# A change to a kernel

A Trainium2 kernel in raw Bass. Each change is traced through the code before it is run; then its result is given, and at the end why.

## The inputs

From the reference program:

~~~python
D_MODEL = 1024
BATCH = 1
SEQ = 512
DEPTH = 2
HEAD_DIM = 64
FOX_HEADS = 8
DIFF_HEADS = 4
DIFF_VDIM = 2 * HEAD_DIM
Q_BLOCK = 128
ROPE_THETA = 10000.0
FOX_W = FOX_HEADS * HEAD_DIM
DIFF_QK_W = DIFF_HEADS * 2 * HEAD_DIM
DIFF_V_W = DIFF_HEADS * DIFF_VDIM
ATTN_IN_W = 3 * FOX_W + FOX_HEADS + 2 * DIFF_QK_W + DIFF_V_W
ATTN_CAT_W = FOX_W + DIFF_V_W
SSM_D_INNER = 2 * D_MODEL
SSM_HEAD_DIM = 64
SSM_HEADS = SSM_D_INNER // SSM_HEAD_DIM
SSM_GROUPS = 8
SSM_STATE = 128
SSM_CONV = 4
SSM_CHUNK = 128
SSM_CONV_DIM = SSM_D_INNER + 2 * SSM_GROUPS * SSM_STATE
SSM_IN_W = SSM_D_INNER + SSM_CONV_DIM + SSM_HEADS
D_FF = ((-(-8 * D_MODEL // 3)) + 255) // 256 * 256
NORM_EPS = 1e-6
GATED_NORM_EPS = 1e-5
N_ATTN_LAYERS = (DEPTH + 1) // 2
N_SSM_LAYERS = DEPTH // 2
kernel_name = "fox_diff_mamba2_hybrid_trunk"
_drawn_inputs = setup_inputs
def setup_inputs(seed: int = 0) -> dict:
    key = jax.random.key(seed)
    k = jax.random.split(key, 20)
    nrm = jax.random.normal
    f32 = jnp.float32
    NA, NM = N_ATTN_LAYERS, N_SSM_LAYERS
    dt0 = jnp.exp(jax.random.uniform(k[11], (NM, SSM_HEADS), f32, math.log(1e-3), math.log(1e-1)))
    return {
        "x": nrm(k[0], (BATCH, SEQ, D_MODEL), f32),
        "norm_mix": 1.0 + 0.02 * nrm(k[1], (DEPTH, D_MODEL), f32),
        "norm_ffn": 1.0 + 0.02 * nrm(k[2], (DEPTH, D_MODEL), f32),
        "attn_w_in": nrm(k[3], (NA, D_MODEL, ATTN_IN_W), f32) * D_MODEL ** -0.5,
        "attn_b_forget": jax.random.uniform(k[4], (NA, FOX_HEADS), f32, 1.0, 4.0),
        "attn_w_out": nrm(k[5], (NA, ATTN_CAT_W, D_MODEL), f32) * ATTN_CAT_W ** -0.5,
        "diff_lambda": 0.1 * nrm(k[6], (NA, 4, HEAD_DIM), f32),
        "diff_subln": 1.0 + 0.02 * nrm(k[7], (NA, DIFF_VDIM), f32),
        "ssm_w_in": nrm(k[8], (NM, D_MODEL, SSM_IN_W), f32) * D_MODEL ** -0.5,
        "ssm_conv_w": nrm(k[9], (NM, SSM_CONV, SSM_CONV_DIM), f32) * SSM_CONV ** -0.5,
        "ssm_conv_b": 0.02 * nrm(k[10], (NM, SSM_CONV_DIM), f32),
        "ssm_dt_bias": dt0 + jnp.log(-jnp.expm1(-dt0)),
        "ssm_a_log": jnp.log(jax.random.uniform(k[12], (NM, SSM_HEADS), f32, 1.0, 16.0)),
        "ssm_d": 1.0 + 0.02 * nrm(k[13], (NM, SSM_HEADS), f32),
        "ssm_norm": 1.0 + 0.02 * nrm(k[14], (NM, SSM_D_INNER), f32),
        "ssm_w_out": nrm(k[15], (NM, SSM_D_INNER, D_MODEL), f32) * SSM_D_INNER ** -0.5,
        "ffn_w_gate": nrm(k[16], (DEPTH, D_MODEL, D_FF), f32) * D_MODEL ** -0.5,
        "ffn_w_up": nrm(k[17], (DEPTH, D_MODEL, D_FF), f32) * D_MODEL ** -0.5,
        "ffn_w_down": nrm(k[18], (DEPTH, D_FF, D_MODEL), f32) * D_FF ** -0.5,
        "final_norm": 1.0 + 0.02 * nrm(k[19], (D_MODEL,), f32),
    }
def setup_inputs(seed=0):
    import zlib
    import numpy as np
    out = dict(_drawn_inputs(seed))
    spreads = {}
    factors = {'norm_ffn': 2.866,
     'diff_subln': 3.948,
     'ssm_conv_b': 3.219,
     'ssm_d': 6.618,
     'ssm_norm': 4.337,
     'final_norm': 2.839}
    for name, (base, spread) in spreads.items():
        noise = np.random.default_rng([zlib.crc32(name.encode()), seed]).standard_normal(out[name].shape)
        drawn = base * np.exp(spread * noise) if base else spread * noise
        out[name] = __import__('jax').numpy.asarray(drawn.astype(out[name].dtype))
    for name, factor in factors.items():
        out[name] = (out[name] * factor).astype(out[name].dtype)
    return out
~~~

## The kernel

This version passes the check below. Parts that the changes do not touch are left out, as marked.

~~~python
from contextlib import ExitStack
import math
import numpy as np
import concourse.bass as bass
from concourse import mybir
F32 = mybir.dt.float32
F32R = mybir.dt.float32r
ALU = mybir.AluOpType
ACT = mybir.ActivationFunctionType
AX = mybir.AxisListType
P = 128
SEQ = 512
DM = 1024
KC = DM // P
NQB = SEQ // P
HD = 64
FOX_HEADS = 8
UNITS = 4
DFF = 2816
FC = DFF // P
DI = 2048
GROUPS = 8
HPG = 4
SSM_HEADS = 32
DOWN_CUT = (8, 8, 6)
EPS = 1e-6
GATED_EPS = 1e-5
LAM_INIT = 0.8 - 0.6 * math.exp(-0.3 * 0)
NEG = -1e30
GPW = 4 * 5 + 4
LOG1P_TERMS = 8
T_ATTN, G_ATTN = 0, 0
T_AO, G_AO = T_ATTN + 6 * UNITS, G_ATTN + 6 * UNITS
T_GU = [T_AO + KC, None]
G_GU = [G_AO + KC, None]
T_DN = [T_GU[0] + 2 * FC, None]
G_DN = [G_GU[0] + 2 * FC, None]
T_SSM, G_SSM = T_DN[0] + 3 * KC, G_DN[0] + KC
T_SO, G_SO = T_SSM + 6 * GROUPS, G_SSM + 6 * GROUPS
T_GU[1], G_GU[1] = T_SO + 2 * KC, G_SO + KC
T_DN[1], G_DN[1] = T_GU[1] + 2 * FC, G_GU[1] + 2 * FC
T_ALL = T_DN[1] + 3 * KC
PRE, RES_AO, RES_DN0, RES_SO, RES_DN1 = 0, KC, 2 * KC, 3 * KC, 4 * KC
def columns(t, c, width=SEQ):
    return t[:, c * width:(c + 1) * width] if isinstance(c, int) else t[:, bass.ds(c * width, width)]
def width_at(t, at, n):
    return t[:, at:at + n] if isinstance(at, int) else t[:, bass.ds(at, n)]
def trunk(nc, xT, w_ff, w_attn, w_ao, w_gu, w_dn, w_dt, w_ssm, w_so, ssm_heads, ssm_params, gains, fox_cols, rope, lam, subln, outT):
    with ExitStack() as ctx:
        sems = {}
        def S(name):
            if name not in sems:
                sems[name] = ctx.enter_context(nc.semaphore(name))
            return sems[name]
        def sb(name, shape, dt=F32, stack=ctx):
            return stack.enter_context(nc.sbuf_tensor(name, shape, dt))
        x = sb("x", [P, KC * SEQ])
        hT = [sb("hT_hi", [P, KC * SEQ], F32R), sb("hT_lo", [P, KC * SEQ], F32R)]
        raw = [sb(f"w_raw{r}", [P, KC * P]) for r in range(2)]
        w_hi = [sb(f"w_hi{r}", [P, KC * P], F32R) for r in range(2)]
        w_lo = [sb(f"w_lo{r}", [P, KC * P], F32R) for r in range(2)]
# ... lines 62 to 70 left out
        gp = sb("ssm_params_sb", [P, GROUPS * GPW])
# ... lines 72 to 155 left out
        acs_dram = nc.dram_tensor("acs_dram", [SSM_HEADS, SEQ], F32, kind="Internal").ap()
        rows_dram = nc.dram_tensor("rows_dram", [2 * FOX_HEADS, SEQ], F32, kind="Internal").ap()
        bank = [ctx.enter_context(nc.psum_tensor(f"bank{b}", [P, SEQ], F32)) for b in range(8)]
        GB = bank[0:2]
        SB = bank[2:4]
        TB = bank[4:6]
        OB = bank[6]
        XB = bank[7]
        OTHER = {"f": "d", "d": "f"}
# ... lines 165 to 173 left out
            def load(T, r, src, blocks=KC):
                sp.wait_ge(S("w_lo"), T + 1)
                sp.dma_start(raw[r][:, 0:blocks * P], src).then_inc(S(f"w_in{r}"), 16)
# ... lines 177 to 218 left out
        @block.gpsimd
        def _(pool):
            pool.nop().then_inc(S("w_lo"), 2)
            pool.memset(ident[:], 0.0).then_inc(S("c_set"), 1)
            pool.memset(ones[:], 1.0).then_inc(S("c_set"), 1)
            pool.memset(negmask[:], 0.0).then_inc(S("c_set"), 1)
            pool.wait_ge(S("c_set"), 3)
# ... lines 226 to 239 left out
            def lo_parts(start, end):
                with pool.Fori(start // 2, end // 2) as i:
                    for r in range(2):
                        pool.wait_ge(S("w_hi"), 2 * i + r + 1)
                        pool.tensor_tensor(w_lo[r][:], raw[r][:], w_hi[r][:].bitcast(F32), ALU.subtract)\
                            .then_inc(S("w_lo"), 1)
            lo_parts(0, T_DN[0])
            pool.wait_ge(S("dt_w_hi"), 1)
            pool.tensor_tensor(dt_w[2][:], dt_w[0][:], dt_w[1][:].bitcast(F32), ALU.subtract).then_inc(S("dt_w_lo"), 1)
            lo_parts(T_DN[0], T_ALL)
        @block.tensor
        def _(pe):
            def hilo(out, lhs, rhs, first, last, lcut, rcut):
                for n, (u, v) in enumerate(((0, 0), (0, 1), (1, 0))):
                    mm = pe.matmul(out, lcut(lhs[u]), rcut(rhs[v]), start=first and n == 0, stop=last and n == 2)
                return mm
            def wblocks(T, G, r, g, rhs, kcs, k0, n_all, rcut):
                if kcs[0] == 0:
                    pe.wait_ge(S("w_lo"), T + 3)
                    if k0 == 0:
                        pe.wait_ge(S("g_out"), G + 1)
                for kc in kcs:
                    mm = hilo(GB[g][:], (w_hi[r], w_lo[r]), rhs, k0 + kc == 0, k0 + kc == n_all - 1,
                              lambda t: t[:, kc * P:(kc + 1) * P], lambda t: rcut(t, k0 + kc))
                return mm
            chunk = columns
            def sum_squares(n):
                pe.wait_ge(S("sq_sum"), KC * (n + 1) + 1)
                pe.matmul(XB[:], ones[:], acc[:], start=True, stop=True).then_inc(S("ms"), 1)
            for name, credit in (("tile_done", 2), ("v_turned", 1), ("turned", 2), ("pv", 5), ("s", 9),
# ... lines 270 to 280 left out
            def gemm(k, u, c):
                j = c // 4 + 3 * (k == "d")
                T = T_ATTN + 6 * u + j
                mm = wblocks(T, T, j % 2, j % 2, hT, [2 * (c % 4), 2 * (c % 4) + 1], 0, KC, chunk)
                if c % 4 == 3:
                    mm.then_inc(S("tile_done"), 1)
# ... lines 287 to 378 left out
            with pe.Fori(0, KC // 2) as i:
                for j in range(2):
                    T, G = T_AO + 2 * i + j, G_AO + 2 * i + j
                    wblocks(T, G, j, j, yT, range(KC), 0, KC, chunk).then_inc(S("tile_done"), 1)
            sum_squares(1)
            def ffn(l, norm):
                with pe.Fori(0, FC) as i:
                    for j in range(2):
                        wblocks(T_GU[l] + 2 * i + j, G_GU[l] + 2 * i + j, j, j, hT, range(KC), 0, KC, chunk)\
                            .then_inc(S("tile_done"), 1)
                pe.wait_ge(S("act_lo"), FC * (l + 1))
                with pe.Fori(0, KC // 2) as i:
                    for j in range(6):
                        m, cut = j // 3, j % 3
                        wblocks(T_DN[l] + 6 * i + j, G_DN[l] + 2 * i + m, j % 2, m, act, range(DOWN_CUT[cut]),
                                sum(DOWN_CUT[:cut]), FC, chunk).then_inc(S("tile_done"), 1)
                sum_squares(norm)
            ffn(0, 2)
            CB, TR, STB, YD, YO, NX = SB[0], SB[1], TB[0], TB[1], OB, XB
            pe.wait_ge(S("dt_w_lo"), 1)
            for kc in range(KC):
                pe.wait_ge(S("h_lo"), 2 * KC + kc + 1)
                mm = hilo(CB[:], dt_w[1:3], hT, kc == 0, kc == KC - 1,
                          lambda t: t[:, kc * P:(kc + 1) * P], lambda t: columns(t, kc))
            mm.then_inc(S("dt_mm"), 1)
            def front(g, j):
                T = T_SSM + 6 * g + j
                wblocks(T, G_SSM + 6 * g + j, j % 2, j % 2, hT, range(KC), 0, KC, chunk)\
                    .then_inc(S("tile_done"), 1)
            def blk(t, c):
                return t[:, c * P:(c + 1) * P]
            def cb_and_turns(g):
                pe.wait_ge(S("bc_lo"), 2 * g + 3)
                pe.wait_ge(S("cb_masked"), g + 1)
                for c in range(NQB):
                    mm = hilo(blk(CB, c), bc[0], bc[1], True, True, lambda t: blk(t, c), lambda t: blk(t, c))
                mm.then_inc(S("cb"), 1)
                pe.wait_ge(S("y_sum"), 2 * g + 1)
                for b, src, n, name in ((TR, xs[0], 4, "x0_turned"), (YD, xs[1], 4, "x1_turned"),
                                        (YO, xs[2], 3, "b_turned")):
                    for c in range(n):
                        mm = pe.transpose(blk(b, c), blk(src, c), ident[:])
                    mm.then_inc(S(name), 1)
            def chunk_state(g, c):
                if c == 0:
                    pe.wait_ge(S("xd_lo"), g + 2)
                    pe.wait_ge(S("bt_lo"), g + 1)
                pe.wait_ge(S("state_out"), 3 * g + (3 if c == 2 else 1))
                hilo(STB[:, (c % 2) * 2 * P:(c % 2 + 1) * 2 * P], bt, xd, True, True,
                     lambda t: blk(t, c), lambda t: t[:, c, :]).then_inc(S("state_mm"), 1)
            def y_diag(g, t):
                if t == 0:
                    pe.wait_ge(S("xp_lo"), g + 1)
                else:
                    pe.wait_ge(S("y_sum"), 2 * g + 2)
                pe.wait_ge(S("m_lo"), HPG * g + 2 * t + 3)
                for c in range(NQB):
                    for r in range(2):
                        mm = hilo(blk(YD, c), xp[2 * t + r], mm_[r], r == 0, r == 1,
                                  lambda w: w[:, c, :], lambda w: blk(w, c))
                mm.then_inc(S("y_diag"), 1)
            def y_off(g, t):
                pe.wait_ge(S("prev_lo"), 3 * g + 3)
                for c in range(1, NQB):
                    mm = hilo(blk(YO, c), prev, bc[1], True, True,
                              lambda w: blk(w, 2 * (c - 1) + t), lambda w: blk(w, c))
                mm.then_inc(S("y_off"), 1)
            def group_ms(g):
                pe.wait_ge(S("g_sq"), 2 * g + 2)
                pe.wait_ge(S("g_ln"), g + 1)
                pe.matmul(NX[:], ones[:], sq[:], start=True, stop=False)
                pe.matmul(NX[:], ones[:], acc[:], start=False, stop=True).then_inc(S("g_ms"), 1)
            def ssm_section(back, ahead):
                def f(j):
                    if ahead is not None:
                        front(ahead, j)
                f(0)
                cb_and_turns(back)
                f(1)
                chunk_state(back, 0)
                chunk_state(back, 1)
                f(2)
                chunk_state(back, 2)
                y_diag(back, 0)
                f(3)
                y_off(back, 0)
                f(4)
                y_diag(back, 1)
                y_off(back, 1)
                f(5)
                group_ms(back)
            front(0, 0)
            front(0, 1)
            pe.wait_ge(S("acs"), 1)
            for c in range(NQB):
# ... lines 474 to 490 left out
                mm.then_inc(S("tile_done"), 1)
            def so(i, js):
                for j in js:
                    m, half = j // 2, j % 2
                    wblocks(T_SO + 4 * i + j, G_SO + 2 * i + m, half, m, gs, range(KC), half * KC, 2 * KC, chunk)\
                        .then_inc(S("tile_done"), 1)
            so(0, (2, 3))
            with pe.Fori(1, KC // 2) as i:
                so(i, range(4))
            sum_squares(3)
            ffn(1, 4)
        @block.scalar
        def _(act_e):
            def w_hi_part(T, half, r):
                act_e.wait_ge(S(f"w_in{r}"), 16 * (half + 1))
                act_e.wait_ge(S("tile_done"), T + 1)
                act_e.activation(w_hi[r][:], raw[r][:], ACT.Copy).then_inc(S("w_hi"), 1)
# ... lines 508 to 512 left out
            def apart():
                act_e.sem_inc(S("act_waited"), 1)
# ... lines 515 to 545 left out
            def exps(n, s):
                N = (s + 1) * P
# ... lines 548 to 552 left out
            def p_hi(k, n, s):
                N = (s + 1) * P
# ... lines 555 to 603 left out
                def w(j):
                    if proj:
                        jj = j0 + j + 2
                        w_hi_part(T0 + j + 2, T_ATTN // 2 + 3 * up + jj // 2, jj % 2)
                def qk(r):
                    if proj:
                        qk_hi(kp, up, np_, r, T0 + 1 + r)
# ... lines 611 to 656 left out
            def ffn(l, R, norm):
                with act_e.Fori(0, FC) as i:
                    w_hi_part(T_GU[l] + 2 * i + 2, T_GU[l] // 2 + i + 1, 0)
                    act_e.wait_ge(S("ffn_z"), FC * l + i + 1)
                    act_e.activation(ft[:], fz[:], ACT.Tanh).then_inc(S("ffn_tanh"), 1)
                    w_hi_part(T_GU[l] + 2 * i + 3, T_GU[l] // 2 + i + 1, 1)
                    act_e.wait_ge(S("ffn_act"), FC * l + i + 1)
                    apart()
                    act_e.activation(columns(act[0], i), fa[:], ACT.Copy).then_inc(S("act_hi"), 1)
                last = l == 1
                if l == 0:
                    act_e.wait_ge(S("dt_in"), 16)
                    copy_ = act_e.activation(dt_w[1][:], dt_w[0][:], ACT.Copy)
                    copy_.then_inc(S("dt_w_hi"), 1)
                def down(i, final):
                    for j in range(6):
                        T = T_DN[l] + 6 * i + j
                        if not (final and j >= 4):
                            w_hi_part(T + 2, T_DN[l] // 2 + 3 * i + j // 2 + 1, j % 2)
                        if j == 0:
                            act_e.wait_ge(S("rb"), norm)
                        if j % 3 == 2:
                            residual(T, R + 2 * i + j // 3, 2 * i + j // 3, norm, not last)
                with act_e.Fori(0, KC // 2 - last) as i:
                    down(i, False)
                if last:
                    down(KC // 2 - 1, True)
                inv_rms(norm)
            ffn(0, RES_DN0, 2)
            CB, TR, STB, YD, YO, NX = SB[0], SB[1], TB[0], TB[1], OB, XB
            def copy(out, in_):
                return act_e.activation(out, in_, ACT.Copy)
            def tanh(n, src, buf, ready, value):
                act_e.wait_ge(S(ready), value)
                act_e.wait_ge(S("silu"), n + 1)
                act_e.activation(tt[buf][:], src[:], ACT.Tanh).then_inc(S("tanh"), 1)
            def w(g, j):
                w_hi_part(T_SSM + 6 * g + j + 2, T_SSM // 2 + 3 * g + j // 2 + 1, j % 2)
            def conv_tanh(g, j):
                tanh(6 * g + j, xs[j], j % 2, "conv", 16 * g + 4 * j + 5)
            def bc_hi(g, j):
                act_e.wait_ge(S("silu"), 6 * g + j + 5)
                if j == 1:
                    act_e.wait_ge(S("y_off"), 2 * g + 2)
                copy(bc[j][0][:], xs[2 + j][:]).then_inc(S("bc_hi"), 1)
# ... lines 702 to 713 left out
            for j in range(3, 6):
                w(0, j)
            for j in range(4):
                conv_tanh(0, j)
            for j in range(2):
                bc_hi(0, j)
            def exp_rows(g):
                act_e.wait_ge(S("ab_in"), 16 * (g + 1))
                act_e.wait_ge(S("y_sum"), 2 * g + 1)
                for t in range(2):
                    for h in range(2):
                        half = slice(HD * h, HD * (h + 1))
                        last = act_e.activation(ea[t][half, :], ab[half, (2 * t + h) * SEQ:(2 * t + h + 1) * SEQ],
                                                ACT.Exp)
                last.then_inc(S("ea"), 1)
            def decay_exp(g, r):
                act_e.wait_ge(S("decay_arg"), HPG * g + r + 1)
                act_e.activation(ab[:, r * SEQ:(r + 1) * SEQ], ab[:, r * SEQ:(r + 1) * SEQ], ACT.Exp)\
                    .then_inc(S("decay"), 1)
            def xp_hi(g):
                act_e.wait_ge(S("x_dt"), g + 1)
                act_e.wait_ge(S("y_diag"), 2 * g + 1)
                for r in range(HPG):
                    half = slice(HD * (r % 2), HD * (r % 2 + 1))
                    last = copy(xp[r][0][:, :, half], xst[:, :, HD * r:HD * (r + 1)])
                last.then_inc(S("xp_hi"), 1)
            def m_hi(g, r):
                act_e.wait_ge(S("m"), HPG * g + r + 2)
                act_e.wait_ge(S("y_diag"), 2 * g + r // 2 + 1)
                copy(mm_[r % 2][0][:], ab[:, r * SEQ:(r + 1) * SEQ]).then_inc(S("m_hi"), 1)
            def prev_hi(g, c):
                act_e.wait_ge(S("state_out"), 3 * g + c + 2)
                if c == 0:
                    act_e.wait_ge(S("y_off"), 2 * g + 2)
                copy(prev[0][:, c * 2 * P:(c + 1) * 2 * P], state[c % 2][:]).then_inc(S("prev_hi"), 1)
            def g_square(g, t):
                act_e.wait_ge(S("gated"), 2 * g + t + 3)
                act_e.wait_ge(S("g_ms"), g + 1)
                apart()
                act_e.activation((sq, acc)[t][:], columns(gT, 2 * g + t), ACT.Square).then_inc(S("g_sq"), 1)
            def ssm_section(g, ahead):
                def wf(j):
                    if ahead is not None:
                        w(ahead, j)
                def tf(j):
                    if ahead is not None:
                        conv_tanh(ahead, j)
                wf(0)
                for t in range(2):
                    tanh(6 * g + 4 + t, zc[t], t, "g_out", G_SSM + 6 * g + 4 + t + 3)
                exp_rows(g)
                for r in range(2):
                    decay_exp(g, r)
                wf(1)
                act_e.wait_ge(S("b_turned"), g + 2)
                act_e.wait_ge(S("state_mm"), 3 * g + 1)
                copy(bt[0][:], YO[:, 0:3 * P]).then_inc(S("bt_hi"), 1)
                xp_hi(g)
                for r in range(2, 4):
                    decay_exp(g, r)
                m_hi(g, 0)
                m_hi(g, 1)
                act_e.wait_ge(S("x_decayed"), g + 1)
                copy(xd[0][:], xst[:, 0:3, :]).then_inc(S("xd_hi"), 1)
                wf(2)
                tf(0)
                prev_hi(g, 0)
                prev_hi(g, 1)
                prev_hi(g, 2)
                m_hi(g, 2)
                wf(3)
                m_hi(g, 3)
                tf(1)
                g_square(g, 0)
                wf(4)
                tf(2)
                g_square(g, 1)
                wf(5)
                tf(3)
                if ahead is not None:
                    bc_hi(ahead, 0)
                    bc_hi(ahead, 1)
                act_e.wait_ge(S("g_ms"), g + 2)
                act_e.wait_ge(S("g_norm"), 2 * g + 1)
                act_e.activation(rg[:], NX[:], ACT.Ln, bias=eps_c[:, 1:2], scale=1.0 / (2 * P)).then_inc(S("g_ln"), 1)
                act_e.wait_ge(S("g_ln"), g + 2)
                act_e.activation(rg[:], rg[:], ACT.Exp, scale=-0.5).then_inc(S("rg"), 1)
# ... lines 801 to 807 left out
            with act_e.Fori(0, KC // 2) as i:
                for j in range(4):
                    T = T_SO + 4 * i + j
# ... lines 811 to 818 left out
        def _(dve):
            made = [0]
            def link(ins):
                made[0] += 1
                ins.then_inc(S("dve_step"), 1)
                dve.wait_ge(S("dve_step"), made[0])
# ... lines 825 to 904 left out
            def p_lo(k, n, s):
                N = (s + 1) * P
# ... lines 907 to 912 left out
                dve.wait_ge(S("tile_done"), T + 3)
                dve.wait_ge(S("v_turned"), n + 1)
                dve.tensor_tensor(vt[:], bank_[:], rb[:], ALU.mult).then_inc(S("g_out"), 1)
# ... lines 916 to 927 left out
                dve.wait_ge(S("tile_done"), T + 3)
# ... lines 929 to 1017 left out
                dve.wait_ge(S("tile_done"), T + 3)
# ... lines 1019 to 1032 left out
                    dve.wait_ge(S("tile_done"), T + 3)
# ... lines 1034 to 1041 left out
                    dve.wait_ge(S("tile_done"), T + 4)
                    dve.tensor_tensor(fu[:], GB[1][:], rb[:], ALU.mult).then_inc(S("g_out"), 1)
# ... lines 1044 to 1059 left out
            CB, TR, STB, YD, YO, NX = SB[0], SB[1], TB[0], TB[1], OB, XB
            def u_out(g, j):
                dve.wait_ge(S("tile_done"), T_SSM + 6 * g + j + 3)
                if j < 4:
                    dve.wait_ge(S("conv"), 16 * g + 1)
                    dve.tensor_tensor(ub[j][:, 3:], GB[j % 2][:], rb[:], ALU.mult).then_inc(S("g_out"), 1)
                else:
                    dve.wait_ge(S("gated"), 2 * g + j - 3)
                    dve.scalar_tensor_tensor(out=zc[j - 4][:], in0=GB[j % 2][:], scalar=0.5, in1=rb[:],
                                             op0=ALU.mult, op1=ALU.mult).then_inc(S("g_out"), 1)
            def par(g, n):
                return columns(gp, g * GPW + n, 1)
            def conv(g, j):
                n = 16 * g + 4 * j
                dve.wait_ge(S("g_out"), G_SSM + 6 * g + j + 3)
                if j < 3:
                    dve.wait_ge(S("b_turned"), g + 1)
                else:
                    dve.wait_ge(S("bc_lo"), 2 * g + 1)
                dve.tensor_scalar(xs[j][:], ub[j][:, 3:], par(g, 5 * j + 3), par(g, 5 * j + 4), ALU.mult, ALU.add)\
                    .then_inc(S("conv"), 1)
                for k in range(3):
                    dve.wait_ge(S("conv"), n + k + 2)
                    dve.scalar_tensor_tensor(out=xs[j][:], in0=ub[j][:, k:k + SEQ], scalar=par(g, 5 * j + k),
                                             in1=xs[j][:], op0=ALU.mult, op1=ALU.add).then_inc(S("conv"), 1)
            def silu(n, t, par_):
                dve.wait_ge(S("tanh"), n + 1)
                dve.scalar_tensor_tensor(out=t[:], in0=tt[par_][:], scalar=1.0, in1=t[:], op0=ALU.add,
                                         op1=ALU.mult).then_inc(S("silu"), 1)
            def sub_lo(lo, src, hi, sem):
                return dve.tensor_tensor(lo, src, hi.bitcast(F32), ALU.subtract)
            def bc_lo(g, j):
                dve.wait_ge(S("bc_hi"), 2 * g + j + 1)
                dve.tensor_tensor(bc[j][1][:], xs[2 + j][:], bc[j][0][:].bitcast(F32), ALU.subtract)\
                    .then_inc(S("bc_lo"), 1)
            for name, credit in (("silu", 2), ("conv", 1), ("cb_masked", 1), ("y_sum", 1), ("state_out", 1),
                                 ("m_lo", 1), ("gated", 2), ("g_norm", 1), ("bc_lo", 1), ("m", 1)):
                dve.nop().then_inc(S(name), credit)
            link(dve.tensor_scalar(gp[:].rearrange("p (g n) -> p g n", n=GPW)[:, :, 0:20],
                                   gp[:].rearrange("p (g n) -> p g n", n=GPW)[:, :, 0:20], 0.5, None, ALU.mult))
# ... lines 1100 to 1132 left out
                silu(j, xs[j], j % 2)
            for j in range(2):
                bc_lo(0, j)
            dve.wait_ge(S("decays"), 2)
            def head_cols(t, g, t2, nchunks):
                at = HPG * g + 2 * t2
                v = t[:].rearrange("p (c h) -> p c h", h=SSM_HEADS)
                v = v[:, 0:nchunks, at:at + 2] if isinstance(at, int) else v[:, 0:nchunks, bass.ds(at, 2)]
                return v.unsqueeze(3).broadcast_to([P, nchunks, 2, HD])
            def decay_args(g, r):
                for c in range(NQB):
                    cut = ab[:, r * SEQ + c * P:r * SEQ + (c + 1) * P]
                    last = dve.tensor_scalar(cut, cut, width_at(nacs, c * SSM_HEADS + HPG * g + r, 1), 0.0,
                                             ALU.add, ALU.min)
                last.then_inc(S("decay_arg"), 1)
            def m_part(g, r):
                dve.wait_ge(S("decay"), HPG * g + r + 1)
                cut = ab[:, r * SEQ:(r + 1) * SEQ]
                dve.tensor_tensor(cut, cut, cbm[:], ALU.mult).then_inc(S("m"), 1)
            def m_lo(g, r):
                dve.wait_ge(S("m_hi"), HPG * g + r + 1)
                dve.tensor_tensor(mm_[r % 2][1][:], ab[:, r * SEQ:(r + 1) * SEQ], mm_[r % 2][0][:].bitcast(F32),
                                  ALU.subtract).then_inc(S("m_lo"), 1)
            def new_state(g, c):
                n = 3 * g + c
                dve.wait_ge(S("state_mm"), 3 * g + max(c, 1) + 2)
                dve.wait_ge(S("state_out"), n + 1)
                src = STB[:, (c % 2) * 2 * P:(c % 2 + 1) * 2 * P]
                if c == 0:
                    dve.tensor_copy(state[0][:], src).then_inc(S("state_out"), 1)
                    return
                if c == 2:
                    dve.wait_ge(S("prev_lo"), n - 1)
                for r in range(HPG):
                    cut = slice(HD * r, HD * (r + 1))
                    last = dve.scalar_tensor_tensor(
                        out=state[c % 2][:, cut], in0=state[(c + 1) % 2][:, cut],
                        scalar=width_at(cdT, c * SSM_HEADS + HPG * g + r, 1), in1=src[:, cut],
                        op0=ALU.mult, op1=ALU.add)
                last.then_inc(S("state_out"), 1)
            def prev_lo(g, c):
                dve.wait_ge(S("prev_hi"), 3 * g + c + 1)
                cut = slice(c * 2 * P, (c + 1) * 2 * P)
                dve.tensor_tensor(prev[1][:, cut], state[c % 2][:], prev[0][:, cut].bitcast(F32), ALU.subtract)\
                    .then_inc(S("prev_lo"), 1)
            def y_sum(g, t):
                y = columns(gT, 2 * g + t)
                y_late = width_at(gT, (2 * g + t) * SEQ + P, SEQ - P)
                dve.wait_ge(S("y_diag"), 2 * g + t + 2)
                dve.wait_ge(S("y_part"), 6 * g + 2)
                dve.tensor_tensor(y, y, YD[:], ALU.add).then_inc(S("y_part"), 1)
                dve.wait_ge(S("y_off"), 2 * g + t + 3)
                dve.wait_ge(S("ea"), g + 1)
                dve.tensor_tensor(ea[t][:, P:], YO[:, P:], ea[t][:, P:], ALU.mult).then_inc(S("y_part"), 1)
                dve.wait_ge(S("y_part"), 6 * g + 2 * t + 4)
                dve.tensor_tensor(y_late, y_late, ea[t][:, P:], ALU.add).then_inc(S("y_sum"), 1)
            def gate(g, t):
                dve.wait_ge(S("y_sum"), 2 * g + t + 2)
                dve.wait_ge(S("silu"), 6 * g + 8)
                y = columns(gT, 2 * g + t)
                dve.tensor_tensor(y, y, zc[t][:], ALU.mult).then_inc(S("gated"), 1)
            def ssm_section(g, ahead):
                def uf(j):
                    if ahead is not None:
                        u_out(ahead, j)
                def cf(j):
                    if ahead is not None:
                        conv(ahead, j)
                def sf(j):
                    if ahead is not None:
                        silu(6 * ahead + j, xs[j], j % 2)
                uf(0)
                dve.wait_ge(S("g_norm"), 2 * g + 1)
                for t in range(2):
                    dve.tensor_scalar(columns(gT, 2 * g + t), xs[t][:], par(g, 20 + t), None, ALU.mult).then_inc(S("y_part"), 1)
                for t in range(2):
                    silu(6 * g + 4 + t, zc[t], t)
                dve.wait_ge(S("ea"), g + 1)
                for r in range(HPG):
                    decay_args(g, r)
                dve.wait_ge(S("cb"), g + 1)
                dve.wait_ge(S("m"), HPG * g + 1)
                dve.tensor_tensor(cbm[:].rearrange("p (c l) -> p c l", l=P), CB[:].rearrange("p (c l) -> p c l", l=P),
                                  causal[:].unsqueeze(1).broadcast_to([P, NQB, P]), ALU.mult)\
                    .then_inc(S("cb_masked"), 1)
                dve.wait_ge(S("xd_lo"), g + 1)
# ... lines 1219 to 1239 left out
                    last = dve.tensor_tensor(cut, cut, head_cols(dsT, g, t, 3), ALU.mult)
                last.then_inc(S("x_decayed"), 1)
                uf(1)
                m_lo(g, 0)
                m_lo(g, 1)
                dve.wait_ge(S("xd_hi"), g + 1)
                dve.tensor_tensor(xd[1][:], xst[:, 0:3, :], xd[0][:].bitcast(F32), ALU.subtract)\
                    .then_inc(S("xd_lo"), 1)
                cf(0)
                m_part(g, 2)
                m_part(g, 3)
                uf(2)
                new_state(g, 0)
                new_state(g, 1)
                sf(0)
                prev_lo(g, 0)
                new_state(g, 2)
                cf(1)
                prev_lo(g, 1)
                prev_lo(g, 2)
                uf(3)
                m_lo(g, 2)
                m_lo(g, 3)
                y_sum(g, 0)
                gate(g, 0)
                sf(1)
                cf(2)
                uf(4)
                y_sum(g, 1)
                gate(g, 1)
                sf(2)
                uf(5)
                cf(3)
                sf(3)
                if ahead is not None:
                    bc_lo(ahead, 0)
                    bc_lo(ahead, 1)
                dve.wait_ge(S("rg"), g + 1)
                for t in range(2):
                    dve.scalar_tensor_tensor(out=columns(gT, 2 * g + t), in0=columns(gT, 2 * g + t), scalar=par(g, 22 + t),
                                             in1=rg[:], op0=ALU.mult, op1=ALU.mult).then_inc(S("g_norm"), 1)
            dve.nop().then_inc(S("xd_lo"), 1)
            with dve.Fori(0, GROUPS - 1) as g:
                ssm_section(g, g + 1)
            ssm_section(GROUPS - 1, None)
            dve.wait_ge(S("g_norm"), 2 * GROUPS + 1)
            with dve.Fori(0, 2 * GROUPS) as c:
                dve.wait_ge(S("gs_hi"), c + 1)
                dve.tensor_tensor(columns(gs[1], c), columns(gT, c), columns(gs[0], c).bitcast(F32), ALU.subtract)\
# ... lines 1289 to 1303 left out
def kernel(**inputs):
# ... lines 1305 to 1307 left out
    def tiles(w, starts, pad=P):
        K = w.shape[0]
        return [w[:, c:c + P].reshape(K // P, P, P).transpose(1, 0, 2).reshape(P, K) for c in starts]
    wi = a["attn_w_in"][0]
    FW = FOX_HEADS * HD
# ... lines 1313 to 1328 left out
    SP_ = a["ssm_w_in"][0]
# ... lines 1330 to 1357 left out
    aps = {k: nc.dram_tensor("in_" + k, v.shape, F32, kind="ExternalInput").ap() for k, v in arrays.items()}
    aps["outT"] = nc.dram_tensor("outT", (KC, P, SEQ), F32, kind="ExternalOutput").ap()
# ... lines 1360 to 1363 left out
~~~

## The check

Each version is built for the chip and then run in the instruction-level simulator with its race detector on. The run must end, and the outputs must be finite and agree with the reference within bounds. A version can fail by a data race, a semaphore race, a deadlock, NaN or inf, wrong values, a read of memory that it has not written, or a refusal by the build. The simulator fills memory that was never written with NaN and refuses most reads of bytes that still belong to an earlier tile.

## Change 1, to the kernel above

~~~diff
--- before.py
+++ after.py
@@ -219,6 +219,7 @@
         @block.gpsimd
         def _(pool):
             pool.nop().then_inc(S("w_lo"), 2)
+            pool.nop().then_inc(S("m_lo"), 1)
             pool.memset(ident[:], 0.0).then_inc(S("c_set"), 1)
             pool.memset(ones[:], 1.0).then_inc(S("c_set"), 1)
             pool.memset(negmask[:], 0.0).then_inc(S("c_set"), 1)
@@ -246,7 +247,32 @@
             lo_parts(0, T_DN[0])
             pool.wait_ge(S("dt_w_hi"), 1)
             pool.tensor_tensor(dt_w[2][:], dt_w[0][:], dt_w[1][:].bitcast(F32), ALU.subtract).then_inc(S("dt_w_lo"), 1)
-            lo_parts(T_DN[0], T_ALL)
+            lo_parts(T_DN[0], T_SSM + 8)
+            def ssm_section(g, ahead):
+                def w(j):
+                    if ahead is not None:
+                        T = T_SSM + 6 * ahead + j + 2
+                        pool.wait_ge(S("w_hi"), T + 1)
+                        pool.tensor_tensor(w_lo[j % 2][:], raw[j % 2][:], w_hi[j % 2][:].bitcast(F32), ALU.subtract)\
+                            .then_inc(S("w_lo"), 1)
+                def m_lo(r):
+                    pool.wait_ge(S("m_hi"), HPG * g + r + 1)
+                    pool.tensor_tensor(mm_[r % 2][1][:], ab[:, r * SEQ:(r + 1) * SEQ], mm_[r % 2][0][:].bitcast(F32),
+                                       ALU.subtract).then_inc(S("m_lo"), 1)
+                w(0)
+                m_lo(0)
+                m_lo(1)
+                w(1)
+                w(2)
+                m_lo(2)
+                m_lo(3)
+                w(3)
+                w(4)
+                w(5)
+            with pool.Fori(0, GROUPS - 1) as g:
+                ssm_section(g, g + 1)
+            ssm_section(GROUPS - 1, None)
+            lo_parts(T_SO + 2, T_ALL)
         @block.tensor
         def _(pe):
             def hilo(out, lhs, rhs, first, last, lcut, rcut):
@@ -263,6 +289,12 @@
                               lambda t: t[:, kc * P:(kc + 1) * P], lambda t: rcut(t, k0 + kc))
                 return mm
             chunk = columns
+            def first_tile(T, G, n):
+                for kc in range(KC):
+                    pe.wait_ge(S("h_lo"), KC * n + kc + 1)
+                    mm = wblocks(T, G, 0, 0, hT, [kc], 0, KC, chunk)
+                mm.then_inc(S("tile_done"), 1)
+                sum_squares(n)
             def sum_squares(n):
                 pe.wait_ge(S("sq_sum"), KC * (n + 1) + 1)
                 pe.matmul(XB[:], ones[:], acc[:], start=True, stop=True).then_inc(S("ms"), 1)
@@ -380,9 +412,10 @@
                 for j in range(2):
                     T, G = T_AO + 2 * i + j, G_AO + 2 * i + j
                     wblocks(T, G, j, j, yT, range(KC), 0, KC, chunk).then_inc(S("tile_done"), 1)
-            sum_squares(1)
             def ffn(l, norm):
-                with pe.Fori(0, FC) as i:
+                first_tile(T_GU[l], G_GU[l], norm - 1)
+                wblocks(T_GU[l] + 1, G_GU[l] + 1, 1, 1, hT, range(KC), 0, KC, chunk).then_inc(S("tile_done"), 1)
+                with pe.Fori(1, FC) as i:
                     for j in range(2):
                         wblocks(T_GU[l] + 2 * i + j, G_GU[l] + 2 * i + j, j, j, hT, range(KC), 0, KC, chunk)\
                             .then_inc(S("tile_done"), 1)
@@ -392,19 +425,21 @@
                         m, cut = j // 3, j % 3
                         wblocks(T_DN[l] + 6 * i + j, G_DN[l] + 2 * i + m, j % 2, m, act, range(DOWN_CUT[cut]),
                                 sum(DOWN_CUT[:cut]), FC, chunk).then_inc(S("tile_done"), 1)
-                sum_squares(norm)
             ffn(0, 2)
             CB, TR, STB, YD, YO, NX = SB[0], SB[1], TB[0], TB[1], OB, XB
+            first_tile(T_SSM, G_SSM, 2)
             pe.wait_ge(S("dt_w_lo"), 1)
             for kc in range(KC):
-                pe.wait_ge(S("h_lo"), 2 * KC + kc + 1)
                 mm = hilo(CB[:], dt_w[1:3], hT, kc == 0, kc == KC - 1,
                           lambda t: t[:, kc * P:(kc + 1) * P], lambda t: columns(t, kc))
             mm.then_inc(S("dt_mm"), 1)
-            def front(g, j):
+            def front(g, j, halves=(0, 1)):
                 T = T_SSM + 6 * g + j
-                wblocks(T, G_SSM + 6 * g + j, j % 2, j % 2, hT, range(KC), 0, KC, chunk)\
-                    .then_inc(S("tile_done"), 1)
+                for h in halves:
+                    mm = wblocks(T, G_SSM + 6 * g + j, j % 2, j % 2, hT, range(h * KC // 2, (h + 1) * KC // 2), 0, KC,
+                                 chunk)
+                if h == 1:
+                    mm.then_inc(S("tile_done"), 1)
             def blk(t, c):
                 return t[:, c * P:(c + 1) * P]
             def cb_and_turns(g):
@@ -449,25 +484,26 @@
                 pe.matmul(NX[:], ones[:], sq[:], start=True, stop=False)
                 pe.matmul(NX[:], ones[:], acc[:], start=False, stop=True).then_inc(S("g_ms"), 1)
             def ssm_section(back, ahead):
-                def f(j):
+                def f(j, halves=(0, 1)):
                     if ahead is not None:
-                        front(ahead, j)
+                        front(ahead, j, halves)
                 f(0)
                 cb_and_turns(back)
                 f(1)
+                f(2, (0,))
                 chunk_state(back, 0)
                 chunk_state(back, 1)
-                f(2)
+                f(2, (1,))
+                y_diag(back, 0)
+                f(3, (0,))
                 chunk_state(back, 2)
-                y_diag(back, 0)
-                f(3)
+                f(3, (1,))
                 y_off(back, 0)
                 f(4)
                 y_diag(back, 1)
                 y_off(back, 1)
                 f(5)
                 group_ms(back)
-            front(0, 0)
             front(0, 1)
             pe.wait_ge(S("acs"), 1)
             for c in range(NQB):
@@ -497,8 +533,8 @@
             so(0, (2, 3))
             with pe.Fori(1, KC // 2) as i:
                 so(i, range(4))
-            sum_squares(3)
             ffn(1, 4)
+            sum_squares(4)
         @block.scalar
         def _(act_e):
             def w_hi_part(T, half, r):
@@ -693,7 +729,15 @@
             def w(g, j):
                 w_hi_part(T_SSM + 6 * g + j + 2, T_SSM // 2 + 3 * g + j // 2 + 1, j % 2)
             def conv_tanh(g, j):
-                tanh(6 * g + j, xs[j], j % 2, "conv", 16 * g + 4 * j + 5)
+                tanh(6 * g + j, xs[j], j % 2, "conv", 12 * g + 3 * j + 4)
+            def z_tanh(g, t):
+                tanh(6 * g + 4 + t, zc[t], t, "g_out", G_SSM + 6 * g + 4 + t + 3)
+            def conv_first(g, j):
+                act_e.wait_ge(S("g_out"), G_SSM + 6 * g + j + 3)
+                act_e.wait_ge(S("b_turned"), g + 1)
+                apart()
+                act_e.activation(xs[j][:], ub[j][:, 3:], ACT.Identity, bias=columns(gp, g * GPW + 5 * j + 4, 1),
+                                 scale=columns(gp, g * GPW + 5 * j + 3, 1)).then_inc(S("conv_first"), 1)
             def bc_hi(g, j):
                 act_e.wait_ge(S("silu"), 6 * g + j + 5)
                 if j == 1:
@@ -714,9 +758,12 @@
             for j in range(3, 6):
                 w(0, j)
             for j in range(4):
+                conv_first(0, j)
                 conv_tanh(0, j)
             for j in range(2):
                 bc_hi(0, j)
+            for t in range(2):
+                z_tanh(0, t)
             def exp_rows(g):
                 act_e.wait_ge(S("ab_in"), 16 * (g + 1))
                 act_e.wait_ge(S("y_sum"), 2 * g + 1)
@@ -727,9 +774,12 @@
                                                 ACT.Exp)
                 last.then_inc(S("ea"), 1)
             def decay_exp(g, r):
-                act_e.wait_ge(S("decay_arg"), HPG * g + r + 1)
-                act_e.activation(ab[:, r * SEQ:(r + 1) * SEQ], ab[:, r * SEQ:(r + 1) * SEQ], ACT.Exp)\
-                    .then_inc(S("decay"), 1)
+                act_e.wait_ge(S("ea"), g + 1)
+                apart()
+                for c in range(NQB):
+                    cut = ab[:, r * SEQ + c * P:r * SEQ + (c + 1) * P]
+                    last = act_e.activation(cut, cut, ACT.Exp, bias=width_at(nacs, c * SSM_HEADS + HPG * g + r, 1))
+                last.then_inc(S("decay"), 1)
             def xp_hi(g):
                 act_e.wait_ge(S("x_dt"), g + 1)
                 act_e.wait_ge(S("y_diag"), 2 * g + 1)
@@ -758,43 +808,51 @@
                 def tf(j):
                     if ahead is not None:
                         conv_tanh(ahead, j)
+                def cf(j):
+                    if ahead is not None:
+                        conv_first(ahead, j)
+                exp_rows(g)
+                decay_exp(g, 0)
                 wf(0)
-                for t in range(2):
-                    tanh(6 * g + 4 + t, zc[t], t, "g_out", G_SSM + 6 * g + 4 + t + 3)
-                exp_rows(g)
-                for r in range(2):
-                    decay_exp(g, r)
-                wf(1)
+                decay_exp(g, 1)
                 act_e.wait_ge(S("b_turned"), g + 2)
                 act_e.wait_ge(S("state_mm"), 3 * g + 1)
                 copy(bt[0][:], YO[:, 0:3 * P]).then_inc(S("bt_hi"), 1)
                 xp_hi(g)
-                for r in range(2, 4):
-                    decay_exp(g, r)
                 m_hi(g, 0)
                 m_hi(g, 1)
+                cf(0)
                 act_e.wait_ge(S("x_decayed"), g + 1)
                 copy(xd[0][:], xst[:, 0:3, :]).then_inc(S("xd_hi"), 1)
-                wf(2)
+                wf(1)
+                cf(1)
+                decay_exp(g, 2)
+                decay_exp(g, 3)
                 tf(0)
                 prev_hi(g, 0)
                 prev_hi(g, 1)
+                wf(2)
+                m_hi(g, 2)
+                m_hi(g, 3)
+                cf(2)
+                tf(1)
                 prev_hi(g, 2)
-                m_hi(g, 2)
                 wf(3)
-                m_hi(g, 3)
-                tf(1)
+                cf(3)
+                tf(2)
                 g_square(g, 0)
+                if ahead is not None:
+                    bc_hi(ahead, 0)
+                tf(3)
                 wf(4)
-                tf(2)
+                if ahead is not None:
+                    bc_hi(ahead, 1)
+                    z_tanh(ahead, 0)
                 g_square(g, 1)
                 wf(5)
-                tf(3)
                 if ahead is not None:
-                    bc_hi(ahead, 0)
-                    bc_hi(ahead, 1)
+                    z_tanh(ahead, 1)
                 act_e.wait_ge(S("g_ms"), g + 2)
-                act_e.wait_ge(S("g_norm"), 2 * g + 1)
                 act_e.activation(rg[:], NX[:], ACT.Ln, bias=eps_c[:, 1:2], scale=1.0 / (2 * P)).then_inc(S("g_ln"), 1)
                 act_e.wait_ge(S("g_ln"), g + 2)
                 act_e.activation(rg[:], rg[:], ACT.Exp, scale=-0.5).then_inc(S("rg"), 1)
@@ -1061,7 +1119,7 @@
             def u_out(g, j):
                 dve.wait_ge(S("tile_done"), T_SSM + 6 * g + j + 3)
                 if j < 4:
-                    dve.wait_ge(S("conv"), 16 * g + 1)
+                    dve.wait_ge(S("conv"), 12 * g + 1)
                     dve.tensor_tensor(ub[j][:, 3:], GB[j % 2][:], rb[:], ALU.mult).then_inc(S("g_out"), 1)
                 else:
                     dve.wait_ge(S("gated"), 2 * g + j - 3)
@@ -1070,16 +1128,11 @@
             def par(g, n):
                 return columns(gp, g * GPW + n, 1)
             def conv(g, j):
-                n = 16 * g + 4 * j
-                dve.wait_ge(S("g_out"), G_SSM + 6 * g + j + 3)
-                if j < 3:
-                    dve.wait_ge(S("b_turned"), g + 1)
-                else:
-                    dve.wait_ge(S("bc_lo"), 2 * g + 1)
-                dve.tensor_scalar(xs[j][:], ub[j][:, 3:], par(g, 5 * j + 3), par(g, 5 * j + 4), ALU.mult, ALU.add)\
-                    .then_inc(S("conv"), 1)
+                n = 12 * g + 3 * j
+                dve.wait_ge(S("conv_first"), 4 * g + j + 1)
                 for k in range(3):
-                    dve.wait_ge(S("conv"), n + k + 2)
+                    if k > 0:
+                        dve.wait_ge(S("conv"), n + k + 1)
                     dve.scalar_tensor_tensor(out=xs[j][:], in0=ub[j][:, k:k + SEQ], scalar=par(g, 5 * j + k),
                                              in1=xs[j][:], op0=ALU.mult, op1=ALU.add).then_inc(S("conv"), 1)
             def silu(n, t, par_):
@@ -1093,7 +1146,7 @@
                 dve.tensor_tensor(bc[j][1][:], xs[2 + j][:], bc[j][0][:].bitcast(F32), ALU.subtract)\
                     .then_inc(S("bc_lo"), 1)
             for name, credit in (("silu", 2), ("conv", 1), ("cb_masked", 1), ("y_sum", 1), ("state_out", 1),
-                                 ("m_lo", 1), ("gated", 2), ("g_norm", 1), ("bc_lo", 1), ("m", 1)):
+                                 ("gated", 2), ("g_norm", 1), ("bc_lo", 1), ("m", 1)):
                 dve.nop().then_inc(S(name), credit)
             link(dve.tensor_scalar(gp[:].rearrange("p (g n) -> p g n", n=GPW)[:, :, 0:20],
                                    gp[:].rearrange("p (g n) -> p g n", n=GPW)[:, :, 0:20], 0.5, None, ALU.mult))
@@ -1133,26 +1186,19 @@
                 silu(j, xs[j], j % 2)
             for j in range(2):
                 bc_lo(0, j)
+            for t in range(2):
+                silu(4 + t, zc[t], t)
             dve.wait_ge(S("decays"), 2)
             def head_cols(t, g, t2, nchunks):
                 at = HPG * g + 2 * t2
                 v = t[:].rearrange("p (c h) -> p c h", h=SSM_HEADS)
                 v = v[:, 0:nchunks, at:at + 2] if isinstance(at, int) else v[:, 0:nchunks, bass.ds(at, 2)]
                 return v.unsqueeze(3).broadcast_to([P, nchunks, 2, HD])
-            def decay_args(g, r):
-                for c in range(NQB):
-                    cut = ab[:, r * SEQ + c * P:r * SEQ + (c + 1) * P]
-                    last = dve.tensor_scalar(cut, cut, width_at(nacs, c * SSM_HEADS + HPG * g + r, 1), 0.0,
-                                             ALU.add, ALU.min)
-                last.then_inc(S("decay_arg"), 1)
             def m_part(g, r):
                 dve.wait_ge(S("decay"), HPG * g + r + 1)
                 cut = ab[:, r * SEQ:(r + 1) * SEQ]
-                dve.tensor_tensor(cut, cut, cbm[:], ALU.mult).then_inc(S("m"), 1)
-            def m_lo(g, r):
-                dve.wait_ge(S("m_hi"), HPG * g + r + 1)
-                dve.tensor_tensor(mm_[r % 2][1][:], ab[:, r * SEQ:(r + 1) * SEQ], mm_[r % 2][0][:].bitcast(F32),
-                                  ALU.subtract).then_inc(S("m_lo"), 1)
+                dve.scalar_tensor_tensor(out=cut, in0=cut, scalar=1.0, in1=cbm[:], op0=ALU.min, op1=ALU.mult)\
+                    .then_inc(S("m"), 1)
             def new_state(g, c):
                 n = 3 * g + c
                 dve.wait_ge(S("state_mm"), 3 * g + max(c, 1) + 2)
@@ -1191,6 +1237,12 @@
                 dve.wait_ge(S("silu"), 6 * g + 8)
                 y = columns(gT, 2 * g + t)
                 dve.tensor_tensor(y, y, zc[t][:], ALU.mult).then_inc(S("gated"), 1)
+            def norm_out(g):
+                dve.wait_ge(S("rg"), g + 1)
+                for t in range(2):
+                    dve.scalar_tensor_tensor(out=columns(gT, 2 * g + t), in0=columns(gT, 2 * g + t),
+                                             scalar=par(g, 22 + t), in1=rg[:], op0=ALU.mult,
+                                             op1=ALU.mult).then_inc(S("g_norm"), 1)
             def ssm_section(g, ahead):
                 def uf(j):
                     if ahead is not None:
@@ -1201,17 +1253,15 @@
                 def sf(j):
                     if ahead is not None:
                         silu(6 * ahead + j, xs[j], j % 2)
+                for t in range(2):
+                    dve.tensor_scalar(columns(gT, 2 * g + t), xs[t][:], par(g, 20 + t), None, ALU.mult)\
+                        .then_inc(S("y_part"), 1)
+                if not (isinstance(g, int) and g == 0):
+                    norm_out(g - 1)
                 uf(0)
-                dve.wait_ge(S("g_norm"), 2 * g + 1)
-                for t in range(2):
-                    dve.tensor_scalar(columns(gT, 2 * g + t), xs[t][:], par(g, 20 + t), None, ALU.mult).then_inc(S("y_part"), 1)
-                for t in range(2):
-                    silu(6 * g + 4 + t, zc[t], t)
-                dve.wait_ge(S("ea"), g + 1)
-                for r in range(HPG):
-                    decay_args(g, r)
                 dve.wait_ge(S("cb"), g + 1)
                 dve.wait_ge(S("m"), HPG * g + 1)
+                dve.wait_ge(S("g_norm"), 2 * g + 1)
                 dve.tensor_tensor(cbm[:].rearrange("p (c l) -> p c l", l=P), CB[:].rearrange("p (c l) -> p c l", l=P),
                                   causal[:].unsqueeze(1).broadcast_to([P, NQB, P]), ALU.mult)\
                     .then_inc(S("cb_masked"), 1)
@@ -1240,48 +1290,46 @@
                     last = dve.tensor_tensor(cut, cut, head_cols(dsT, g, t, 3), ALU.mult)
                 last.then_inc(S("x_decayed"), 1)
                 uf(1)
-                m_lo(g, 0)
-                m_lo(g, 1)
                 dve.wait_ge(S("xd_hi"), g + 1)
                 dve.tensor_tensor(xd[1][:], xst[:, 0:3, :], xd[0][:].bitcast(F32), ALU.subtract)\
                     .then_inc(S("xd_lo"), 1)
                 cf(0)
-                m_part(g, 2)
-                m_part(g, 3)
-                uf(2)
                 new_state(g, 0)
                 new_state(g, 1)
                 sf(0)
                 prev_lo(g, 0)
+                prev_lo(g, 1)
+                uf(2)
+                m_part(g, 2)
+                m_part(g, 3)
+                cf(1)
+                sf(1)
                 new_state(g, 2)
-                cf(1)
-                prev_lo(g, 1)
+                cf(2)
                 prev_lo(g, 2)
                 uf(3)
-                m_lo(g, 2)
-                m_lo(g, 3)
+                sf(2)
                 y_sum(g, 0)
                 gate(g, 0)
-                sf(1)
-                cf(2)
+                if ahead is not None:
+                    bc_lo(ahead, 0)
+                cf(3)
+                sf(3)
                 uf(4)
+                if ahead is not None:
+                    bc_lo(ahead, 1)
                 y_sum(g, 1)
                 gate(g, 1)
-                sf(2)
                 uf(5)
-                cf(3)
-                sf(3)
                 if ahead is not None:
-                    bc_lo(ahead, 0)
-                    bc_lo(ahead, 1)
-                dve.wait_ge(S("rg"), g + 1)
-                for t in range(2):
-                    dve.scalar_tensor_tensor(out=columns(gT, 2 * g + t), in0=columns(gT, 2 * g + t), scalar=par(g, 22 + t),
-                                             in1=rg[:], op0=ALU.mult, op1=ALU.mult).then_inc(S("g_norm"), 1)
+                    for t in range(2):
+                        silu(6 * ahead + 4 + t, zc[t], t)
             dve.nop().then_inc(S("xd_lo"), 1)
-            with dve.Fori(0, GROUPS - 1) as g:
+            ssm_section(0, 1)
+            with dve.Fori(1, GROUPS - 1) as g:
                 ssm_section(g, g + 1)
             ssm_section(GROUPS - 1, None)
+            norm_out(GROUPS - 1)
             dve.wait_ge(S("g_norm"), 2 * GROUPS + 1)
             with dve.Fori(0, 2 * GROUPS) as c:
                 dve.wait_ge(S("gs_hi"), c + 1)
~~~

### Trace

1. Hunks in order.
- Pool: one `m_lo` credit; `lo_parts(T_DN[0], T_ALL)` is split; new `ssm_section` does `w` (`w_lo`) and `m_lo` (`mm_[.][1]`).
- PE: `first_tile` (GB[0], `h_lo`, `tile_done`, then `sum_squares`); `ffn` peels trip 0; `front` gets `halves`; section order changes; `sum_squares(4)` moves to the end.
- ACT: `conv_first` (xs, `conv_first`), `z_tanh`, `decay_exp` with a `nacs` bias and no clamp, section reordered, wait on `g_norm` before Ln removed.
- DVE: `conv` counts 12 per group; `decay_args` and `m_lo` removed; `m_part` clamps with min 1; `norm_out` deferred by one group; z silus one group ahead.

2. Tile constants. T_AO=24, T_GU0=32, T_DN0=76, T_SSM=100, T_SO=148, T_GU1=164, T_DN1=208, T_ALL=232. G_SSM=84.

3. Do the Pool pieces cover each tile once? `lo_parts(76,108)` covers 76..107. Section g covers `T_SSM + 6*(g+1) + j + 2` = 108+6g+j: 108..113 at g=0, 126..131 at g=3, 144..149 at g=6. `lo_parts(150,232)` follows. Parity of T equals j%2, and `w_hi >= T+1` is the old value. Every tile is covered once.

4. Pool order against ACT order. ACT: wf0, m_hi0, m_hi1, wf1, wf2, m_hi2, m_hi3, wf3, wf4, wf5. Pool: w0, m_lo0, m_lo1, w1, w2, m_lo2, m_lo3, w3, w4, w5. The orders match, so no cycle arises between these two.

5. Pool `m_lo` memory. It reads ab and `mm_[r%2][0]` after `m_hi >= 4g+r+1`. `m_hi` waited on `m`, so DVE's ab write is covered, and on `y_diag 2g + r//2 + 1`, so PE's earlier read of `mm_` is covered. Only Pool now increments `m_lo`: 1 credit plus 4 per group. PE waits 4g+3 and 4g+5, the same totals. All operands are SBUF, legal for GpSimd.

6. `first_tile`. It waits `h_lo >= 8n+kc+1`; n=2 gives 17..24, the removed waits. `wblocks` gets `[kc]`, so its weight and output waits fire at kc=0, start at 0 and stop at 7. Does `sum_squares` after it deadlock? Tile T_GU0 needs weight 32, which ACT prepares two tiles ahead of need, and `g_out >= 33`, meaning output 30. It does not need `ms`. Tile 33 needs output 31; tile 34 needs output 32, whose `rb` follows `ms`, already issued. The norms are 1, 2, 3 and finally 4, each once. Parts of residual and inv_rms are left out.

7. `conv_first` writes xs on ACT; who still reads xs? For xs[0:2], DVE's `y_part` initialisation reads them, now at the section's start. ACT waits on `g_out` of the ahead tile j, incremented by a later DVE operation, and the Trainium skill's VectorE page says a next operation starts only after the pipe empties. PE transposes are covered by `b_turned >= g+2`. xs[2] and xs[3] were read by `bc_lo` in the previous section, earlier on DVE than `uf(2)` and `uf(3)`. The removed `bc_lo` wait is thus replaced by `g_out`.

8. Conv counts. One credit, then 3 per tile. k=1 waits n+2 and k=2 waits n+3; tanh waits 12g+3j+4. For g=0, j=0 these are 2, 3, 4; for g=3, j=2 tanh waits 46 = 1+36+9; for g=7, j=3 it waits 97 = 1+96. `u_out` waits 12g+1, all earlier groups, so ub is free. gp was halved before `u_out`, so conv_first's scale and bias are ready.

9. Is `nacs` ready for ACT? Its writer is in left-out lines. If it is DVE's prologue before `silu(j)`, ACT's `bc_hi` wait on `silu` orders it. `ab_in` orders ab itself. After exp_rows, `ea >= g+1` separates in-place exp from its reads.

10. Does exp without the clamp break the result? Above the diagonal acs[l]-acs[s] is positive. With dt about 0.15 and A near 16, 128 steps give about 300, so exp can reach inf. `m_part` takes `min(., 1.0)` before multiplying by cbm: inf becomes 1, times a masked 0 gives 0. min(exp(a),1) equals exp(min(a,0)), and no inf*0 occurs. Inf does stand in ab briefly; the check as worded requires finite outputs. A stricter intermediate check would catch it, so this remains a risk.

11. Is rg overwritten before `norm_out(g-1)` reads it? ACT's Ln(g) waits `g_ms g+2`, which waits `g_sq 2g+2`, which waits `gated 2g+4`, a DVE operation issued after `norm_out(g-1)`. This chain replaces the deleted wait. g_norm reaches 2g+1 before cbm; at the end 1+16=17 meets the final wait.

12. z path. Tanh numbers on ACT run 6g+0..5 in order, and silus on DVE likewise. `u_out(ahead,4)` needs `gated 2g+3`, from `gate(g,0)`, which precedes it; `uf(5)` follows `gate(g,1)`. `gate` waits silu 6g+8, already reached in the previous section.

13. Section walk, g=0. PE: f0, turns, f1, half f2 (weight 108 from wf0, output from uf0), states 0 and 1, second half, y_diag0. DVE: xd_lo, cf0, new states 0 and 1, prev_lo0 and prev_lo1, uf2, m_part2 and m_part3. ACT reaches wf2 once tile 108 is done, then m_hi2 and m_hi3 after y_diag0. chunk_state 2 needs `state_out 3`, already met; DVE's new_state 2 follows it. `prev_lo2` precedes uf3, and y_off0 needs `prev_lo >= 3`. Then bc_hi0; f4 needs uf2 and weight 110 from wf2; y_diag1 needs y_sum0; y_off1 frees bc_hi1; bc_lo1 precedes y_sum1; uf5, g_square1, z1, group_ms. Every wait is met earlier. The middle trips shift by constants; section 7 has no ahead work.

14. PSUM. Split f2 and f3 accumulate in GB[0] and GB[1] while other matmuls use other banks, so no start flag clears their bits. chunk_state 2 writes STB after new_state 1 is out, by `state_out 3g+3`.

15. Prologue. ACT's conv_first(0,0) follows w(0,5), which needs tile 105, hence `u_out(0,3)`. A DVE conv issued before that output would lock. Those DVE lines are left out, as is the position of the ab load that exp_rows now awaits before wf0. Neither can be decided.

16. Weighing. No certain fault was found on printed lines. The riskiest new access is ACT's write of xs[0:2] after DVE's `y_part` read, closed by `act_e.wait_ge(S("g_out"), G_SSM + 6 * g + j + 3)`. Remaining doubts are the transient inf in ab and the two left-out orders. The forecast is a pass.

Verdict before the run: it passes the check (chance of passing: 70 in 100).

### Result

The version produced NaN or inf.

~~~text
NonfiniteError: dt.float32@acs_rows_set+512:[[2048, 128], [1, 128]]_acted has 349 nonfinite elements, 2.130126953125%
~~~

## Trying a fix

Step 10 found this fault. `_acted` marks the activation in `decay_exp`; `acs_rows_set` is likely `ab`, and `[[2048, 128], [1, 128]]` one c-cut, 349 of whose 16384 elements are nonfinite. The `min` in `m_part` follows too late. A repair must clamp before `ACT.Exp`; DVE's single add-and-min needs no further tile.

~~~diff
--- before.py
+++ after.py
@@ -775,10 +775,7 @@
                 last.then_inc(S("ea"), 1)
             def decay_exp(g, r):
-                act_e.wait_ge(S("ea"), g + 1)
-                apart()
-                for c in range(NQB):
-                    cut = ab[:, r * SEQ + c * P:r * SEQ + (c + 1) * P]
-                    last = act_e.activation(cut, cut, ACT.Exp, bias=width_at(nacs, c * SSM_HEADS + HPG * g + r, 1))
-                last.then_inc(S("decay"), 1)
+                act_e.wait_ge(S("decay_arg"), HPG * g + r + 1)
+                act_e.activation(ab[:, r * SEQ:(r + 1) * SEQ], ab[:, r * SEQ:(r + 1) * SEQ], ACT.Exp)\
+                    .then_inc(S("decay"), 1)
             def xp_hi(g):
                 act_e.wait_ge(S("x_dt"), g + 1)
@@ -1195,4 +1192,10 @@
                 v = v[:, 0:nchunks, at:at + 2] if isinstance(at, int) else v[:, 0:nchunks, bass.ds(at, 2)]
                 return v.unsqueeze(3).broadcast_to([P, nchunks, 2, HD])
+            def decay_args(g, r):
+                for c in range(NQB):
+                    cut = ab[:, r * SEQ + c * P:r * SEQ + (c + 1) * P]
+                    last = dve.tensor_scalar(cut, cut, width_at(nacs, c * SSM_HEADS + HPG * g + r, 1), 0.0,
+                                             ALU.add, ALU.min)
+                last.then_inc(S("decay_arg"), 1)
             def m_part(g, r):
                 dve.wait_ge(S("decay"), HPG * g + r + 1)
@@ -1260,4 +1263,7 @@
                     norm_out(g - 1)
                 uf(0)
+                dve.wait_ge(S("ea"), g + 1)
+                for r in range(HPG):
+                    decay_args(g, r)
                 dve.wait_ge(S("cb"), g + 1)
                 dve.wait_ge(S("m"), HPG * g + 1)
~~~

Every argument of the exponential is now at most 0, so no inf is written. The wait on `ea` keeps the in-place write behind `exp_rows`, and `decay_arg` reaches 4g+r+1 in order. ACT now waits for DVE before `wf(0)`, but `uf(0)` needs only a tile whose weights the previous section prepared, so no cycle arises. A hidden race in the reordered `xs` accesses, or a fault on left-out lines, remains the main risk. Chance of passing: 77 in 100.

The patched version passed the check.

The run confirms that clamping before the exp removes the nonfinite values and that the new waits do not deadlock; the patched version was not run on a chip. The patch cures the overflow. It gives up the part of the change that moved the `nacs` addition from DVE to ACT, and it makes `decay_exp` wait for DVE again. The `ALU.min` with 1.0 in `m_part` is no longer needed for the clamp and could go.

## Why change 1 failed

The check lists "NaN or inf" as a failure of its own, and the run shows it applied to an instruction's output, not only to the kernel's outputs. Before the change, `decay_args` applied `ALU.add, ALU.min` with 0.0 to every argument before the exp. That protected the masked positions, where the sum of a falling cumulative value and its negated counterpart is positive and an fp32 exp overflows above about 88.7.

On a chip the harm is not evident from the code: the arguments that overflow are finite, and if exp gives +inf or any other value above 1 for them, `ALU.min` makes it 1 before the product with `cbm`, so the final values should be finite. That is not run.

The trace in hindsight. Step 10 saw the inf but judged it wrongly: it held that "the check as worded requires finite outputs". The check lists "NaN or inf" among the failures without limiting it to outputs. With `ssm_a_log` reaching log 16 and 128 steps in a chunk, the step's own estimate of about 300 made the overflow foreseeable. Its algebra, that min(exp(a), 1) equals exp(min(a, 0)), holds for the final value only. Step 16 demoted this finding to a doubt.

Step 7 also leaned on the DRAIN too broadly: the VectorE page says it is a start-to-start gap, not a data-visibility fence, and that an op which is not held starts earlier. The `g_out` wait it named is unchanged in the patched version, which passed.

To carry over. When a clamp moves from an exp's argument to its result, bound the unclamped argument over masked positions too, and compare it with about 88.7 for fp32; a later min or mask does not help where the check inspects intermediates.
